# A change to a kernel

A Trainium2 kernel in Tile for eight cores. Each change is traced through the code before it is run; then its result is given, and at the end why.

## The inputs

From the reference program:

~~~python
D_MODEL = 1024
BATCH = 1
SEQ = 256
DEPTH = 2
CHUNK = 64
N_A_LAYERS = max(1, DEPTH // 2)
N_B_LAYERS = DEPTH - N_A_LAYERS
GLA_HEADS = 4
GLA_DK = D_MODEL // 2 // GLA_HEADS
GLA_DV = D_MODEL // GLA_HEADS
GLA_GATE_RANK = 16
GLA_GATE_TAU = 16.0
GLA_HK = GLA_HEADS * GLA_DK
GLA_HV = GLA_HEADS * GLA_DV
GLA_IN = 2 * GLA_HK + 2 * GLA_HV + GLA_GATE_RANK
DIFF_HEADS = 8
DIFF_DH = D_MODEL // (2 * DIFF_HEADS)
DIFF_DV = 2 * DIFF_DH
DIFF_QK = DIFF_HEADS * DIFF_DH
Q_BLOCK = 128
REL_BUCKETS = 32
REL_MAX_DIST = 128
MOE_GROUPS = 4
MOE_EXPERTS_PER_GROUP = 4
MOE_EXPERTS = MOE_GROUPS * MOE_EXPERTS_PER_GROUP
MOE_TOPK = 2
MOE_FF = D_MODEL // 2
DEEPNORM_ALPHA = (2.0 * DEPTH) ** 0.25
DEEPNORM_BETA = (8.0 * DEPTH) ** -0.25
LN_EPS = 1e-5
NEG_INF = -1e30
kernel_name = 'hybrid_gla_diffattn_hmoe_yoco'
_drawn_inputs = setup_float32
def setup_float32(seed: int = 0) -> dict:
    key = jax.random.key(0)
    ks = jax.random.split(key, 24)
    def nrm(k, shape, scale):
        return jax.random.normal(k, shape, jnp.float32) * scale
    D = D_MODEL
    return {
        'x': nrm(ks[0], (BATCH, SEQ, D), 1.0),
        'a_w_in': nrm(ks[1], (N_A_LAYERS, D, GLA_IN), D ** -0.5),
        'a_w_gate2': nrm(ks[2], (N_A_LAYERS, GLA_GATE_RANK, GLA_HK), GLA_GATE_RANK ** -0.5),
        'a_b_gate': nrm(ks[3], (N_A_LAYERS, GLA_HK), 0.1),
        'a_g_norm': 1.0 + nrm(ks[4], (N_A_LAYERS, GLA_HV), 0.02),
        'a_w_out': nrm(ks[5], (N_A_LAYERS, GLA_HV, D), GLA_HV ** -0.5 * DEEPNORM_BETA),
        'kv_w': nrm(ks[6], (D, 2 * DIFF_QK + DIFF_HEADS * DIFF_DV), D ** -0.5),
        'b_w_q': nrm(ks[7], (N_B_LAYERS, D, 2 * DIFF_QK), D ** -0.5),
        'b_lam_q1': nrm(ks[8], (N_B_LAYERS, DIFF_DH), 0.1),
        'b_lam_k1': nrm(ks[9], (N_B_LAYERS, DIFF_DH), 0.1),
        'b_lam_q2': nrm(ks[10], (N_B_LAYERS, DIFF_DH), 0.1),
        'b_lam_k2': nrm(ks[11], (N_B_LAYERS, DIFF_DH), 0.1),
        'b_g_sub': 1.0 + nrm(ks[12], (N_B_LAYERS, DIFF_DV), 0.02),
        'b_w_out': nrm(ks[13], (N_B_LAYERS, DIFF_HEADS * DIFF_DV, D), (DIFF_HEADS * DIFF_DV) ** -0.5 * DEEPNORM_BETA),
        'rel_table': nrm(ks[14], (REL_BUCKETS, DIFF_HEADS), 0.2),
        'moe_w_group': nrm(ks[15], (DEPTH, D, MOE_GROUPS), D ** -0.5),
        'moe_b_group': nrm(ks[16], (DEPTH, MOE_GROUPS), 0.01),
        'moe_w_router': nrm(ks[17], (DEPTH, D, MOE_EXPERTS), D ** -0.5),
        'moe_b_router': nrm(ks[18], (DEPTH, MOE_GROUPS, MOE_EXPERTS_PER_GROUP), 0.01),
        'moe_w_gate': nrm(ks[19], (DEPTH, MOE_EXPERTS, D, MOE_FF), D ** -0.5),
        'moe_w_up': nrm(ks[20], (DEPTH, MOE_EXPERTS, D, MOE_FF), D ** -0.5),
        'moe_w_down': nrm(ks[21], (DEPTH, MOE_EXPERTS, MOE_FF, D), MOE_FF ** -0.5 * DEEPNORM_BETA),
        'ln_g': 1.0 + nrm(ks[22], (DEPTH, 2, D), 0.02),
        'ln_b': nrm(ks[23], (DEPTH, 2, D), 0.02),
    }
def setup_float32(seed=0):
    import zlib
    import numpy as np
    out = dict(_drawn_inputs(seed))
    spreads = {}
    factors = {'a_b_gate': 4.601,
     'a_g_norm': 7.799,
     'b_lam_k1': 8.0,
     'b_lam_q2': 8.0,
     'b_g_sub': 8.0,
     'moe_b_group': 7.457,
     'moe_b_router': 7.872}
    for name, (base, spread) in spreads.items():
        noise = np.random.default_rng([zlib.crc32(name.encode()), seed]).standard_normal(out[name].shape)
        drawn = base * np.exp(spread * noise) if base else spread * noise
        out[name] = jnp.asarray(drawn.astype(out[name].dtype))
    for name, factor in factors.items():
        out[name] = (out[name] * factor).astype(out[name].dtype)
    return out
def setup_inputs():
    return {k: jnp.asarray(v).astype(jnp.bfloat16) for k, v in setup_float32(0).items()}
~~~

## The kernel

This version passes the check below. Parts that the changes do not touch are left out, as marked.

~~~python
import math
import numpy as np
import concourse.bass as bass
from concourse import mybir
BF = mybir.dt.bfloat16
F32 = mybir.dt.float32
I32 = mybir.dt.int32
ALU = mybir.AluOpType
ACT = mybir.ActivationFunctionType
AX = mybir.AxisListType
G = [list(range(8))]
R8 = ("core_a", "core_b", "hbm")
# ... lines 13 to 15 left out
LAMBDA_INIT = 0.8 - 0.6 * math.exp(-0.3)
# ... lines 17 to 25 left out
        "moe_w_gate": (None, R8, None, None),
        "moe_w_up": (None, R8, None, None),
        "moe_w_down": (None, R8, None, None),
    }
def rel_bucket_of(rel):
    n = abs(rel)
    base = 16 if rel > 0 else 0
    if n < 8:
        return base + n
    large = 8
    for i, edge in enumerate(BUCKET_EDGES):
        if n >= edge:
            large = 9 + i
    return base + min(large, 15)
BUCKET_EDGES = (12, 16, 23, 32, 46, 64, 91)
C_ID, C_TRI, C_PRE, C_IOTA, C_CH, C_PM, C_U, C_END = 0, 128, 256, 384, 672, 680, 808, 872
B_E, B_SJ, B_END = 0, 384, 512
def const_block():
    c = np.zeros((128, C_END), np.float32)
    p = np.arange(128)
    c[:, C_ID:C_ID + 128] = np.eye(128)
    c[:, C_TRI:C_TRI + 128] = (p[:, None] > p[None, :]) & (p[:, None] // 64 == p[None, :] // 64)
    c[:, C_PRE:C_PRE + 128] = p[:, None] <= p[None, :]
    slot = np.arange(288) + 1
    c[:, C_IOTA:C_IOTA + 288] = np.where(slot <= 256, slot, 512)[None, :]
    c[:, C_CH:C_CH + 2] = p[:, None] // 64 == np.arange(2)[None, :]
    c[p, C_PM + ((p // 16) % 4) * 32 + (p // 64) * 16 + p % 16] = 1.0
    for u in range(2):
        c[p, C_U + u * 32 + u * 16 + p % 16] = 1.0
    return c
def short_block():
    c = np.zeros((32, B_END), np.float32)
    for idx in range(383):
        c[rel_bucket_of(idx - 255), B_E + idx] = 1.0
    p = np.arange(128)
    c[(p // 16) % 4, B_SJ + p] = 1.0
    return c
def sel_block():
    p = np.arange(128)
    key = (p // 64) * 16 + p % 16
    return (key[:, None] == key[None, :]).astype(np.float32) / 1024.0
def kernel(tc, ins, outs):
    import ml_dtypes
    nc = tc.nc
    out = outs[0]
    pid_s = nc.sync.partition_id()
    pid_v = nc.vector.partition_id()
    pid_g = nc.gpsimd.partition_id()
    head = nc.sync.snap(pid_s // 2)
    cst_d = nc.inline_tensor(const_block().astype(ml_dtypes.bfloat16), name="cst_d")
    sht_d = nc.inline_tensor(short_block().astype(ml_dtypes.bfloat16), name="sht_d")
    sel_d = nc.inline_tensor(sel_block(), name="sel_d")
    sync_dep = mybir.DependencyInfo(mybir.DependencyClass.Sync, mybir.DependencyReason.DATA)
    from contextlib import ExitStack
# ... lines 80 to 86 stand in the diff
        def T(name, shape, dt=BF):
# ... lines 88 to 95 stand in the diff
            dma(out=x_sb[:, t, :], in_=ins["x"][0, t * 128:(t + 1) * 128, :])
        cst = T("cst", [128, C_END])
        nc.scalar.dma_start(out=cst[:], in_=cst_d[:, :])
        ident = cst[:, C_ID:C_ID + 128]
        w_in = ins["a_w_in"][0].rearrange("(k p) f -> p k f", p=128)
        wlr = T("wlr", [128, 8, 16])
        dma(out=wlr[:], in_=w_in[:, :, 3072:3088])
        wk = T("wk_w", [128, 8, 128])
        dma(out=wk[:], in_=w_in[:, :, bass.ds(head * 128 + 512, 128)])
        wv = T("wv_w", [128, 8, 256])
        dma(out=wv[:], in_=w_in[:, :, bass.ds(head * 256 + 1024, 256)])
        wr = T("wr_w", [128, 8, 128])
        dma(out=wr[:], in_=w_in[:, :, bass.ds(pid_s * 128 + 2048, 128)])
        wq = T("wq_w", [128, 8, 128])
        dma(out=wq[:], in_=w_in[:, :, bass.ds(head * 128, 128)])
        wo = [T(f"wo{l}", [128, 1024]) for l in range(2)]
        dma(out=wo[0][:], in_=ins["a_w_out"][0])
        gdma = nc.gpsimd.dma_start
# ... lines 114 to 133 stand in the diff
        for i, n in enumerate(("b_lam_q1", "b_lam_k1", "b_lam_q2", "b_lam_k2")):
# ... lines 135 to 143 stand in the diff
            dma(after, out=rw[:, l, :, 4:20], in_=ins["moe_w_router"][l].rearrange("(k c) e -> c k e", c=128))
        ewg = [[T(f"ewg{l}{e}", [128, 8, 512]) for e in range(2)] for l in range(2)]
        ewu = [[T(f"ewu{l}{e}", [128, 8, 512]) for e in range(2)] for l in range(2)]
        ewd = [[T(f"ewd{l}{e}", [128, 4, 1024]) for e in range(2)] for l in range(2)]
        def moe_pieces(l):
            out_ = []
            for e in range(2):
                for dst, n in ((ewg[l][e], "moe_w_gate"), (ewu[l][e], "moe_w_up")):
                    src = ins[n][l, e].rearrange("(k p) f -> p k f", p=128)
                    for h in range(2):
                        out_.append((dst[:, h * 4:(h + 1) * 4, :], src[:, h * 4:(h + 1) * 4, :]))
            for e in range(2):
                src = ins["moe_w_down"][l, e].rearrange("(k p) f -> p k f", p=128)
                for h in range(2):
                    out_.append((ewd[l][e][:, h * 2:(h + 1) * 2, :], src[:, h * 2:(h + 1) * 2, :]))
            return out_
        pieces = [moe_pieces(l) for l in range(2)]
        def load_pieces(l, n, after=None):
            for _ in range(n):
                dst, src = pieces[l].pop(0)
# ... lines 164 to 179 stand in the diff
        onesq2 = T("onesq2", [128, 128])
        nc.vector.memset(onesq2[:], 1.0 / 128.0)
        copy_rr = [0]
# ... lines 183 to 202 stand in the diff
            for k in range(8):
                nc.tensor.transpose(pt[:, k * 128:(k + 1) * 128], x_sb[:, t, k * 128:(k + 1) * 128], ident)
            for hf in range(2):
                evac(xT[:, hf * 4:hf * 4 + 4, t * 128:(t + 1) * 128],
                     pt[:, hf * 512:(hf + 1) * 512].rearrange("p (k t) -> p k t", k=4))
        lrT = T("lrT", [17, 256])
        nc.vector.memset(lrT[:], 1.0)
        p0 = bank()
        for k in range(8):
            mm(p0[0:16, 0:256], lhsT=wlr[:, k, :], rhs=xT[:, k, :], start=(k == 0), stop=(k == 7))
        nc.vector.tensor_copy(lrT[0:16, :], p0[0:16, 0:256])
# ... lines 214 to 250 stand in the diff
        rt = T("rt", [128, 256], F32)
# ... lines 252 to 257 stand in the diff
        Sb = T("Sb", [128, 4, 256])
        for c in range(4):
            t, lo = c // 2, (c % 2) * 64
            sp = bank()
            mm(sp[:, 0:256], lhsT=kd[lo:lo + 64, t * 128:(t + 1) * 128], rhs=vs[lo:lo + 64, t, :], start=True, stop=True)
            if c == 0:
                nc.vector.tensor_copy(S[:, c, :], sp[:, 0:256])
            else:
                nc.vector.scalar_tensor_tensor(S[:, c, :], S[:, c - 1, :], dec[:, c:c + 1], sp[:, 0:256], op0=ALU.mult, op1=ALU.add)
            nc.scalar.copy(Sb[:, c, :], S[:, c, :])
        op_ = bank()
        for c in range(4):
            for hf in range(2):
                mm(op_[:, hf * 256 + c * 64:hf * 256 + c * 64 + 64], lhsT=Sb[:, c, hf * 128:(hf + 1) * 128],
                   rhs=qT[:, c * 64:(c + 1) * 64], start=True, stop=True)
        osq = T("osq", [128, 512])
        nc.scalar.activation(osq[:], op_[:], ACT.Square)
        half = nc.vector.snap(pid_v % 2)
        og = T("og", [128, 256])
        nc.vector.scalar_tensor_tensor(og[:], op_[:, bass.ds(half * 256, 256)], gnh[:, 0:1], sr[:], op0=ALU.mult, op1=ALU.mult)
        rstd = T("rstd", [128, 2], F32)
        rsd = T("rsd", [128, 2], F32)
        def rms(nh, ones):
            b = bank()
            for t in range(2):
                for hf in range(nh):
                    mm(b[:, t:t + 1], lhsT=osq[:, hf * 256 + t * 128:hf * 256 + t * 128 + 128], rhs=ones[:, 0:1],
                       start=(hf == 0), stop=(hf == nh - 1))
            nc.scalar.activation(rsd[:], b[:, 0:2], ACT.Sqrt, bias=eps_t[:])
            nc.vector.reciprocal(rstd[:], rsd[:])
        rms(2, onesq)
        ybuf = T("ybuf", [128, 2, 1024])
        recv = T("recv", [128, 2, 1024])
        def outproj(og_t, w):
            for t in range(2):
                for hf in range(2):
                    b = bank()
# ... lines 295 to 313 stand in the diff
                    n += cc.remote_dma_broadcast_einops(
                        recv[:, t, :], ybuf[:, t, :], remote_sem=cc.sems[0],
                        rearrange="R (S i) f -> S (R i) f", sizes=dict(S=8, i=16))
                cc.wait_inc(cc.sems[0], n, acquire=[recv[:]])
            for u in range(2):
                for g in range(4):
                    c0 = (g % 2) * 512 + u * 256
                    mm(b[g * 32:(g + 1) * 32, 0:256], lhsT=cst[:, C_U + u * 32:C_U + u * 32 + 32],
                       rhs=recv[:, g // 2, c0:c0 + 256], start=False, stop=(u == 1), tile_position=(0, g * 32))
            return b
        hb = T("hb", [128, 256])
        h32 = T("h32", [128, 256], F32)
        zf = T("zf", [128, 256], F32)
        zu = T("zu", [128, 256], F32)
        zs = T("zs", [128, 256], F32)
        st2 = T("st2", [128, 2], F32)
        lnt = T("lnt", [128, 4], F32)
        def owner_ln(i, b):
            z = b[:, 0:256]
            nc.scalar.activation(zs[:], z, ACT.Square, accum_out=st2[:, 1:2])
# ... lines 334 to 347 stand in the diff
        def transpose_h():
# ... lines 349 to 358 stand in the diff
            for j in range(4):
                for hf in range(2):
                    k = j * 2 + hf
                    mm(b[0:32, 0:20], lhsT=hT[:, hf, j * 32:(j + 1) * 32],
                       rhs=rw[:, l, k, :], start=False, stop=(k == 7))
            gm = wk_.tile([32, 8], F32, name="gm")
            ngm, gs, rg, nm, es_, rs = (gm[:, k:k + 1] for k in range(6))
            nc.vector.tensor_reduce(ngm, b[0:32, 0:4], axis=AX.X, op=ALU.max, negate=True)
            ge = wk_.tile([32, 4], F32, name="ge")
            nc.scalar.activation(ge[:], b[0:32, 0:4], ACT.Exp, bias=ngm, accum_out=gs)
            pen = wk_.tile([32, 4], F32, name="pen")
            nc.vector.tensor_scalar(pen[:], b[0:32, 0:4], ngm, 1e30, op0=ALU.add, op1=ALU.mult)
            em = wk_.tile([32, 16], F32, name="em")
            nc.vector.tensor_tensor(em[:].rearrange("p (g e) -> p g e", g=4), b[0:32, 4:20].rearrange("p (g e) -> p g e", g=4),
                                    pen[:].unsqueeze(2).to_broadcast([32, 4, 4]), op=ALU.add)
            nc.vector.tensor_reduce(nm, em[:], axis=AX.X, op=ALU.max, negate=True)
            m8 = wk_.tile([32, 8], F32, name="m8")
            nc.vector.max(m8[:], em[:])
            nc.vector.reciprocal(rg, gs)
            ex = wk_.tile([32, 16], F32, name="ex")
            nc.scalar.activation(ex[:], em[:], ACT.Exp, bias=nm)
# ... lines 380 to 387 stand in the diff
                    n += cc.remote_dma_broadcast_einops(
                        hall[:, t, :], hb[t * 64:(t + 1) * 64, :], remote_sem=cc.sems[0],
# ... lines 390 to 395 stand in the diff
                    rearrange="R (t i) (S e) -> S (R i) t e", sizes=dict(S=8, t=2, i=16, e=2))
                cc.wait_inc(cc.sems[0], n, acquire=[hall[:]])
                cc.wait_inc(cc.sems[1], m, acquire=[w2[:]])
        iota = cst[:, C_IOTA:C_IOTA + 288]
        posm = T("posm", [128, 4], F32)
        w2h = T("w2h", [128, 4], F32)
        P_ = T("P_", [128, 2, 2 * 96])
        Pw = T("Pw", [128, 2, 2 * 96])
        PwT = T("PwT", [128, 2, 256])
        xe = xT
        hd = T("hd", [128, 2, 4, 96])
        tg = T("tg", [128, 2, 384], F32)
        tu = T("tu", [128, 2, 384], F32)
# ... lines 409 to 414 stand in the diff
            it = iota[:, r * C:(r + 1) * C]
            Pv = P_[:, :, 0:2 * C]
            Pwv = Pw[:, :, 0:2 * C]
            for t in range(2):
                nc.vector.tensor_tensor(Pv[:, t, :].rearrange("p (e s) -> p e s", e=2), it.unsqueeze(1).to_broadcast([128, 2, C]),
                                        posm[:, 2 * t:2 * t + 2].unsqueeze(2).to_broadcast([128, 2, C]), op=ALU.is_equal)
                nc.gpsimd.tensor_tensor(Pwv[:, t, :].rearrange("p (e s) -> p e s", e=2), Pv[:, t, :].rearrange("p (e s) -> p e s", e=2),
                                        w2h[:, 2 * t:2 * t + 2].unsqueeze(2).to_broadcast([128, 2, C]), op=ALU.mult)
            kb = 512 // (2 * C)
            for q in range(8 // kb):
                b = bank()
                for kk in range(kb):
                    k = q * kb + kk
                    for t in range(2):
                        mm(b[:, kk * 2 * C:(kk + 1) * 2 * C], lhsT=hall[:, t, k * 128:(k + 1) * 128],
                           rhs=Pv[:, t, :], start=(t == 0), stop=(t == 1))
                evac(xe[:, q * kb:(q + 1) * kb, 0:2 * C], b[:, 0:kb * 2 * C].rearrange("p (k s) -> p k s", k=kb))
            for e in range(2):
                gb = []
                for w in (ewg[l][e], ewu[l][e]):
                    b = bank()
                    for m in range(4):
                        for k in range(8):
                            mm(b[:, m * C:(m + 1) * C], lhsT=w[:, k, m * 128:(m + 1) * 128], rhs=xe[:, k, e * C:(e + 1) * C],
                               start=(k == 0), stop=(k == 7))
                    gb.append(b[:, 0:4 * C])
                tgv, tuv = tg[:, e, 0:4 * C], tu[:, e, 0:4 * C]
                nc.scalar.activation(tgv, gb[0], ACT.Tanh, scale=0.5)
                nc.vector.scalar_tensor_tensor(tuv, tgv, 1.0, gb[0], op0=ALU.add, op1=ALU.mult)
                nc.vector.tensor_tensor(hd[:, e, :, 0:C], tuv.rearrange("p (m s) -> p m s", m=4),
                                        gb[1].rearrange("p (m s) -> p m s", m=4), op=ALU.mult)
                if e == 0:
                    b = bank(BF, 1024)
                    if two:
                        for t in range(2):
                            nc.tensor.transpose(b[:, t * 128:(t + 1) * 128], Pwv[:, t, :], ident)
                        nc.scalar.copy(PwT[:, 0, :], b[:, 0:256])
                    else:
                        for ee in range(2):
                            for t in range(2):
                                nc.tensor.transpose(b[0:C, ee * 256 + t * 128:ee * 256 + (t + 1) * 128], Pwv[:, t, ee * C:(ee + 1) * C], ident)
                        nc.scalar.copy(PwT[0:C, :, :].rearrange("p e t -> p (e t)"), b[0:C, 0:512])
            if two:
                for hf in range(2):
                    b = bank()
                    for m in range(4):
                        for e in range(2):
                            mm(b[e * 64:(e + 1) * 64, :], lhsT=hd[:, e, m, 0:C], rhs=ewd[l][e][:, m, hf * 512:(hf + 1) * 512],
                               start=(m == 0), stop=(m == 3))
                    evac(ye[:, 0, hf * 512:(hf + 1) * 512], b[:])
            else:
                for e in range(2):
                    for hf in range(2):
                        b = bank()
                        for m in range(4):
                            mm(b[0:C, :], lhsT=hd[:, e, m, 0:C], rhs=ewd[l][e][:, m, hf * 512:(hf + 1) * 512],
                               start=(m == 0), stop=(m == 3))
                        evac(ye[0:C, e, hf * 512:(hf + 1) * 512], b[0:C, :])
            for t in range(2):
                for hf in range(2):
                    b = bank()
                    cols = slice(hf * 512, (hf + 1) * 512)
                    if two:
                        mm(b[:], lhsT=PwT[:, 0, t * 128:(t + 1) * 128], rhs=ye[:, 0, cols], start=True, stop=True)
                    else:
                        for e in range(2):
# ... lines 481 to 487 stand in the diff
            C = CAPS[l]
            w2f = w2[:].rearrange("p t e -> p (t e)")
            mask = wk_.tile([128, 4], BF, name="mask")
            nc.vector.tensor_scalar(mask[:], w2f, 0.0, None, op0=ALU.is_gt)
            nc.vector.tensor_scalar(w2h[:], w2f, 0.5, None, op0=ALU.mult)
# ... lines 493 to 506 stand in the diff
                with tc.If(n > r * C):
                    moe_round(l, r)
# ... lines 509 to 556 stand in the diff
            n = cc.remote_dma_broadcast_einops(hTa[:], hT[:].rearrange("p h t -> p (h t)"), remote_sem=cc.sems[0], repeat="R p f -> S p R f")
            cc.wait_inc(cc.sems[0], n, acquire=[hTa[:]])
        hv = hTa[:].rearrange("p r (h j t i) -> p h j t r i", h=2, t=2, j=4)
        def hblk(k):
            return hv[:, k % 2, k // 2]
        qkb = []
        for which in range(2):
            b = bank()
            for k in range(8):
                mm(b[:, 0:256], lhsT=wqk[:, k, 2 * which:2 * which + 2, :], rhs=hblk(k), start=(k == 0), stop=(k == 7))
            qkb.append(b)
# ... lines 568 to 575 stand in the diff
            mm(b[:, 0:256], lhsT=wav[:, k, :], rhs=hblk(k), start=(k == 0), stop=(k == 7))
        vT = T("vT", [128, 256])
        nc.scalar.copy(vT[:], b[:, 0:256])
        b = bank(BF, 1024)
        for t in range(2):
# ... lines 581 to 625 stand in the diff
            ns = [cc.remote_dma_broadcast_einops(
                hall[:, t, :], hb[t * 64:(t + 1) * 64, :], remote_sem=cc.sems[t],
                repeat="R (j i) f -> S (R i) (j f)", sizes=dict(j=4, i=16, f=256)) for t in range(2)]
            for t in range(2):
                cc.wait_inc(cc.sems[t], ns[t], acquire=[hall[:, t, :]])
        for t in range(2):
            nc.sync.dma_start(out=ov[t], in_=hall[:, t, :])
~~~

## The check

Each version is built for the chip and then run in the instruction-level simulator with its race detector on. The run must end, and the outputs must be finite and agree with the reference within bounds. A version can fail by a data race, a semaphore race, a deadlock, NaN or inf, wrong values, a read of memory that it has not written, or a refusal by the build. The simulator fills memory that was never written with NaN and refuses most reads of bytes that still belong to an earlier tile. Tile gives a tile its slot at its first write; tiles of one tag take their slots in the order in which the code first writes them, while other ready work may be reordered; a deadlock over slots is found when the kernel is built. The race detector takes semaphore waits and drains, with what follows from them, as order. Queue order serves between TensorE's matmuls and transposes, except in the row-tile case below; on another engine it does not order a compute instruction's write after an earlier compute instruction's read, whatever the distance. It also counts as data races, when nothing orders them, two engines on one PSUM bank and 32-partition quadrant, reads included; two matmuls from different row tiles of one tiling mode into one bank and quadrant; and two Pool instructions in which different Q7 cores both read or both write the same 16 partitions, the cores being counted from each operand's start partition. A wait on an engine's compute instruction covers its earlier compute instructions. Most reads of SBUF or PSUM bytes last written under another tensor's name are refused, padding included.

## Change 1, to the kernel above

~~~diff
--- before.py
+++ after.py
@@ -80,7 +80,8 @@
     with ExitStack() as es:
         sb = es.enter_context(tc.sbuf_pool(name="sb", bufs=1))
         wk_ = es.enter_context(tc.sbuf_pool(name="wk", bufs=2))
-        ps = es.enter_context(tc.psum_pool(name="ps", bufs=8))
+        ps = es.enter_context(tc.psum_pool(name="ps", bufs=7))
+        pz = es.enter_context(tc.psum_pool(name="pz", bufs=1))
         dr = es.enter_context(tc.tile_pool(name="dr", bufs=1, space=bass.MemoryType.DRAM))
         def bank(dt=F32, cols=512):
             return ps.tile([128, cols], dt, name="bank", tag="bank")
@@ -88,8 +89,8 @@
             return sb.tile(shape, dt, name=name)
         def dma(after=None, **kw):
             d = nc.sync.dma_start(**kw)
-            if after is not None:
-                tc.add_manual_dep(d.ins, after.ins.name, sync_dep)
+            for g in after or ():
+                tc.add_manual_dep(d.ins, g.ins.name, sync_dep)
             return d
         x_sb = T("x_sb", [128, 2, 1024])
         for t in range(2):
@@ -114,20 +115,23 @@
         wg2 = T("wg2", [17, 128])
         gdma(out=wg2[0:16, :], in_=ins["a_w_gate2"][0])
         gdma(out=wg2[16:17, :], in_=ins["a_b_gate"][:, :])
+        lnp = T("lnp", [4, 2, 4, 256])
+        for i, n in enumerate(("ln_g", "ln_b")):
+            gdma(out=lnp[:, i, :, :], in_=ins[n][:, :, :].rearrange("l s (j f) -> j (l s) f", j=4))
+        sht = T("sht", [32, B_END])
+        gdma(out=sht[:], in_=sht_d[:, :])
         gn = T("gn", [128, 1])
         gdma(out=gn[:], in_=ins["a_g_norm"][:, :].rearrange("o p -> p o"))
+        sel = T("sel", [128, 128], F32)
+        gdma(out=sel[:], in_=sel_d[:, :])
         xo = T("xo", [128, 256])
         for t in range(2):
             for j in range(4):
                 gdma(out=xo[t * 64 + j * 16:t * 64 + j * 16 + 16, :],
                      in_=ins["x"][0, bass.ds(pid_g * 16 + t * 128, 16), j * 256:(j + 1) * 256])
-        sht = T("sht", [32, B_END])
-        gdma(out=sht[:], in_=sht_d[:, :])
-        sel = T("sel", [128, 128], F32)
-        gdma(out=sel[:], in_=sel_d[:, :])
-        lnp = T("lnp", [4, 2, 4, 256])
-        for i, n in enumerate(("ln_g", "ln_b")):
-            gdma(out=lnp[:, i, :, :], in_=ins[n][:, :, :].rearrange("l s (j f) -> j (l s) f", j=4))
+        rb = T("rb", [1, 2, 20])
+        gdma(out=rb[:, :, 0:4], in_=ins["moe_b_group"][:, :].unsqueeze(0))
+        gdma(out=rb[:, :, 4:20], in_=ins["moe_b_router"][:, :, :].rearrange("l g e -> l (g e)").unsqueeze(0))
         tcol = T("tcol", [32, 1])
         gdma(out=tcol[:], in_=ins["rel_table"][:, :])
         lamv = T("lamv", [128, 4, 64])
@@ -135,9 +139,6 @@
             gdma(out=lamv[:, i, :], in_=ins[n][:, :].to_broadcast([128, 64]))
         gsub = T("gsub", [128, 1])
         gdma(out=gsub[:], in_=ins["b_g_sub"][:, :].rearrange("o p -> p o"))
-        rb = T("rb", [1, 2, 20])
-        gdma(out=rb[:, :, 0:4], in_=ins["moe_b_group"][:, :].unsqueeze(0))
-        gdma(out=rb[:, :, 4:20], in_=ins["moe_b_router"][:, :, :].rearrange("l g e -> l (g e)").unsqueeze(0))
         rw = T("rw", [128, 2, 8, 20])
         def load_rw(l, after=None):
             dma(after, out=rw[:, l, :, 0:4], in_=ins["moe_w_group"][l].rearrange("(k c) e -> c k e", c=128))
@@ -164,16 +165,17 @@
                 dma(after, out=dst, in_=src)
         wqk = T("wqk", [128, 8, 4, 64])
         wav = T("wav", [128, 8, 128])
-        def load_attn(after=None):
-            kvw = ins["kv_w"][:, :].rearrange("(k p) f -> p k f", p=128)
-            qw = ins["b_w_q"][0].rearrange("(k p) f -> p k f", p=128)
+        kvw = ins["kv_w"][:, :].rearrange("(k p) f -> p k f", p=128)
+        qw = ins["b_w_q"][0].rearrange("(k p) f -> p k f", p=128)
+        def load_attn_qk(after=None):
             for i, (src, base) in enumerate(((qw, 0), (qw, 512), (kvw, 0), (kvw, 512))):
                 dma(after, out=wqk[:, :, i, :], in_=src[:, :, bass.ds(pid_s * 64 + base, 64)])
+        def load_attn_v(after=None):
             dma(after, out=wav[:], in_=kvw[:, :, bass.ds(pid_s * 128 + 1024, 128)])
             dma(after, out=wo[1][:], in_=ins["b_w_out"][0])
         load_rw(0)
-        load_pieces(0, 4)
-        ones_bf = T("ones_bf", [128, 128])
+        load_pieces(0, 3)
+        ones_bf = T("ones_bf", [128, 512])
         nc.vector.memset(ones_bf[:], 1.0)
         onesq = T("onesq", [128, 128])
         nc.vector.memset(onesq[:], 1.0 / 256.0)
@@ -183,20 +185,26 @@
         def evac(dst, src):
             copy_rr[0] ^= 1
             if copy_rr[0]:
-                nc.vector.tensor_copy(dst, src)
-            else:
-                nc.scalar.copy(dst, src)
+                return nc.vector.tensor_copy(dst, src)
+            return nc.scalar.copy(dst, src)
         mm = nc.tensor.matmul
         eps_t = T("eps_t", [128, 1], F32)
         nc.vector.memset(eps_t[:], EPS)
         scr = T("scr", [128, 1], F32)
         pinned = tc.keep_in_program_order
-        def table(f):
-            pinned(nc.scalar.activation(scr[:], eps_t[:], f))
+        order_dep = mybir.DependencyInfo(mybir.DependencyClass.NoSync, mybir.DependencyReason.DATA)
+        def table(f, behind=None):
+            a = nc.scalar.activation(scr[:], eps_t[:], f)
+            if behind is None:
+                pinned(a)
+            else:
+                tc.add_manual_dep(a.ins, behind.ins.name, order_dep)
         def warm(n):
             b = bank()
             for _ in range(n):
-                pinned(mm(b[:], lhsT=ident, rhs=cst[:, 0:512], start=True, stop=True))
+                pinned(mm(b[:], lhsT=ones_bf[:, 0:128], rhs=ones_bf[:], start=True, stop=True))
+        table(ACT.Softplus)
+        warm(7)
         xT = T("xT", [128, 8, 256])
         for t in range(2):
             pt = bank(BF, 1024)
@@ -214,37 +222,35 @@
         zp = bank()
         for t in range(2):
             mm(zp[:, t * 128:(t + 1) * 128], lhsT=lrT[:, t * 128:(t + 1) * 128], rhs=wg2[:], start=True, stop=True)
-        za = T("za", [128, 256], F32)
-        nc.scalar.activation(za[:], zp[:, 0:256], ACT.Abs)
-        nc.scalar.activation(za[:], za[:], ACT.Exp, scale=-1.0)
-        zl = T("zl", [128, 256], F32)
-        nc.scalar.activation(zl[:], za[:], ACT.Ln, bias=1.0)
         la = T("la", [128, 256])
-        nc.vector.scalar_tensor_tensor(la[:], zp[:, 0:256], 0.0, zl[:], op0=ALU.min, op1=ALU.subtract)
+        sp_ = nc.scalar.activation(la[:], zp[:, 0:256], ACT.Softplus, scale=-1.0)
+        table(ACT.Exp, sp_)
+        kd = T("kd", [128, 256])
+        kp = bank()
+        for t in range(2):
+            for k in range(8):
+                mm(kp[:, t * 128:(t + 1) * 128], lhsT=xT[:, k, t * 128:(t + 1) * 128], rhs=wk[:, k, :], start=(k == 0), stop=(k == 7))
+        vs = T("vs", [128, 2, 256])
+        vp = bank()
+        for t in range(2):
+            for k in range(8):
+                mm(vp[:, t * 256:(t + 1) * 256], lhsT=xT[:, k, t * 128:(t + 1) * 128], rhs=wv[:, k, :], start=(k == 0), stop=(k == 7))
+        nc.scalar.copy(vs[:].rearrange("p t v -> p (t v)"), vp[:])
         cp = bank()
         for t in range(2):
             mm(cp[:, t * 128:(t + 1) * 128], lhsT=cst[:, C_TRI:C_TRI + 128], rhs=la[:, t * 128:(t + 1) * 128], start=True, stop=True)
             mm(cp[:, 256 + 2 * t:258 + 2 * t], lhsT=la[:, t * 128:(t + 1) * 128], rhs=cst[:, C_CH:C_CH + 2], start=True, stop=True)
         ek = T("ek", [128, 260], F32)
-        nc.scalar.activation(ek[:], cp[:, 0:260], ACT.Exp, scale=1.0 / 16.0)
+        nc.scalar.activation(ek[:], cp[:, 0:260], ACT.Exp, scale=-1.0 / 16.0)
         dec = ek[:, 256:260]
-        kd = T("kd", [128, 256])
-        kp = bank()
-        for t in range(2):
-            for k in range(8):
-                mm(kp[:, t * 128:(t + 1) * 128], lhsT=xT[:, k, t * 128:(t + 1) * 128], rhs=wk[:, k, :], start=(k == 0), stop=(k == 7))
         nc.vector.tensor_tensor(kd[:], kp[:, 0:256], ek[:, 0:256], op=ALU.mult)
-        vs = T("vs", [128, 2, 256])
-        vp = bank()
-        for t in range(2):
-            for k in range(8):
-                mm(vp[:, t * 256:(t + 1) * 256], lhsT=xT[:, k, t * 128:(t + 1) * 128], rhs=wv[:, k, :], start=(k == 0), stop=(k == 7))
-        nc.scalar.copy(vs[:].rearrange("p t v -> p (t v)"), vp[:])
-        qT = T("qT", [128, 256])
-        qp = bank()
-        for k in range(8):
-            mm(qp[:, 0:256], lhsT=wq[:, k, :], rhs=xT[:, k, :], start=(k == 0), stop=(k == 7))
-        nc.scalar.mul(qT[:], qp[:, 0:256], 128.0 ** -0.5)
+        lng = T("lng", [128, 4, 256])
+        lnb = T("lnb", [128, 4, 256])
+        for i, dst in enumerate((lng, lnb)):
+            for hf in range(2):
+                b = bank()
+                pinned(mm(b[:], lhsT=sht[0:4, B_SJ:B_SJ + 128], rhs=lnp[:, i, hf * 2:hf * 2 + 2, :], start=True, stop=True))
+                pinned(evac(dst[:, hf * 2:hf * 2 + 2, :].rearrange("p a f -> p (a f)"), b[:]))
         rp = bank()
         for k in range(8):
             mm(rp[:, 0:256], lhsT=wr[:, k, :], rhs=xT[:, k, :], start=(k == 0), stop=(k == 7))
@@ -252,6 +258,11 @@
         nc.scalar.activation(rt[:], rp[:, 0:256], ACT.Tanh, scale=0.5)
         sr = T("sr", [128, 256], F32)
         nc.vector.scalar_tensor_tensor(sr[:], rt[:], 1.0, rp[:, 0:256], op0=ALU.add, op1=ALU.mult)
+        qT = T("qT", [128, 256])
+        qp = bank()
+        for k in range(8):
+            mm(qp[:, 0:256], lhsT=wq[:, k, :], rhs=xT[:, k, :], start=(k == 0), stop=(k == 7))
+        nc.scalar.mul(qT[:], qp[:, 0:256], 128.0 ** -0.5)
         gnh = T("gnh", [128, 1], F32)
         nc.scalar.mul(gnh[:], gn[:], 0.5)
         S = T("S", [128, 4, 256], F32)
@@ -295,19 +306,19 @@
                     mm(b[:], lhsT=og_t[:, t * 128:(t + 1) * 128], rhs=w[:, hf * 512:(hf + 1) * 512], start=True, stop=True)
                     dst = ybuf[:, t, hf * 512:(hf + 1) * 512]
                     if hf == 0:
-                        nc.vector.tensor_scalar(dst, b[:], rstd[:, t:t + 1], None, op0=ALU.mult)
+                        v_ = nc.vector.tensor_scalar(dst, b[:], rstd[:, t:t + 1], None, op0=ALU.mult)
                     else:
-                        last = nc.scalar.activation(dst, b[:], ACT.Copy, scale=rstd[:, t:t + 1])
-            return last
+                        a_ = nc.scalar.activation(dst, b[:], ACT.Copy, scale=rstd[:, t:t + 1])
+            return v_, a_
         alphaI = T("alphaI", [128, 128], F32)
         nc.vector.tensor_scalar(alphaI[:], ident, ALPHA, None, op0=ALU.mult)
         xo32 = T("xo32", [128, 256], F32)
         nc.gpsimd.tensor_copy(xo32[:], xo[:])
-        def to_owner(res, nwarm=6):
-            b = bank()
+        def residual(res):
+            b = pz.tile([128, 512], F32, name="zb")
             mm(b[:, 0:256], lhsT=alphaI[:], rhs=res, start=True, stop=False)
-            table(ACT.Sqrt)
-            warm(nwarm)
+            return b
+        def to_owner(b):
             with tc.collective(replica_groups=G, shared_outs=[recv[:]], sems=1) as cc:
                 n = 0
                 for t in range(2):
@@ -334,14 +345,16 @@
             nc.vector.tensor_scalar(zf[:], z, 1.0, 0.0, op0=ALU.mult, op1=ALU.add, accum_out=st2[:, 0:1])
             s = bank()
             mm(s[:, 0:2], lhsT=sel[:], rhs=st2[:], start=True, stop=True)
-            mean, var, sd, rs = (lnt[:, k:k + 1] for k in range(4))
+            var, sd, rs = (lnt[:, k:k + 1] for k in range(3))
+            mean = lnt[:, 3:4]
             nc.vector.tensor_copy(mean, s[:, 0:1])
             nc.vector.scalar_tensor_tensor(var, mean, mean, s[:, 1:2], op0=ALU.mult, op1=ALU.subtract, reverse1=True)
-            nc.scalar.activation(sd, var, ACT.Sqrt, bias=eps_t[:])
-            table(ACT.Exp)
+            sq = nc.scalar.activation(sd, var, ACT.Sqrt, bias=eps_t[:])
+            if i < 3:
+                table(ACT.Exp, sq)
             nc.vector.scalar_tensor_tensor(zu[:], zf[:], mean, lng[:, i, :], op0=ALU.subtract, op1=ALU.mult)
             nc.vector.reciprocal(rs, sd)
-            nc.vector.scalar_tensor_tensor(hb[:], zu[:], rs, lnb[:, i, :], op0=ALU.mult, op1=ALU.add)
+            gates["hb"] = nc.vector.scalar_tensor_tensor(hb[:], zu[:], rs, lnb[:, i, :], op0=ALU.mult, op1=ALU.add)
             if i < 3:
                 nc.vector.scalar_tensor_tensor(h32[:], zu[:], rs, lnb[:, i, :], op0=ALU.mult, op1=ALU.add)
         hT = T("hT", [128, 2, 128])
@@ -349,10 +362,12 @@
             b = bank(BF, 1024)
             for hf in range(2):
                 nc.tensor.transpose(b[:, hf * 128:(hf + 1) * 128], hb[:, hf * 128:(hf + 1) * 128], cst[:, C_PM:C_PM + 128])
-            nc.vector.tensor_copy(hT[:].rearrange("p h t -> p (h t)"), b[:, 0:256])
+            gates["hT"] = nc.vector.tensor_copy(hT[:].rearrange("p h t -> p (h t)"), b[:, 0:256])
         hall = T("hall", [128, 2, 1024])
         w2 = T("w2", [128, 2, 2], F32)
         cmb = T("cmb", [32, 16], F32)
+        router_out = [None]
+        gates = {}
         def router(l):
             b = bank()
             mm(b[0:32, 0:20], lhsT=ones_bf[0:1, 0:32], rhs=rb[:, l, :], start=True, stop=False)
@@ -380,8 +395,8 @@
             ex2 = wk_.tile([32, 16], F32, name="ex2")
             nc.vector.scalar_tensor_tensor(ex2[:], em[:], m8[:, 1:2], ex[:], op0=ALU.is_ge, op1=ALU.mult, accum_out=es_)
             nc.vector.reciprocal(rs, es_)
-            nc.vector.tensor_scalar(cmb[:], ex2[:], rs, rg, op0=ALU.mult, op1=ALU.mult)
-        def gather_h(l):
+            router_out[0] = nc.vector.tensor_scalar(cmb[:], ex2[:], rs, rg, op0=ALU.mult, op1=ALU.mult)
+        def gather_h(l, on_cmb=None):
             with tc.collective(replica_groups=G, shared_outs=[hall[:], w2[:]], sems=2) as cc:
                 n = 0
                 for t in range(2):
@@ -390,6 +405,7 @@
                         repeat="R (j i) f -> S (R i) (j f)", sizes=dict(j=4, i=16, f=256))
                 transpose_h()
                 router(l)
+                gates["cmb"] = router_out[0]
                 warm(8)
                 m = cc.remote_dma_broadcast_einops(
                     w2[:], cmb[:], remote_sem=cc.sems[1],
@@ -409,6 +425,7 @@
         ye = T("ye", [128, 2, 1024])
         cnt_f = T("cnt_f", [128, 4], F32)
         cnt_i = T("cnt_i", [1, 1], I32)
+        tail = {}
         def moe_round(l, r):
             C = CAPS[l]
             two = C <= 64
@@ -481,7 +498,7 @@
                             mm(b[:], lhsT=PwT[0:C, e, t * 128:(t + 1) * 128], rhs=ye[0:C, e, cols], start=(e == 0), stop=(e == 1))
                     dst = ybuf[:, t, cols]
                     if r == 0:
-                        evac(dst, b[:])
+                        tail[hf] = evac(dst, b[:])
                     else:
                         nc.vector.tensor_tensor(dst, dst, b[:], op=ALU.add)
         def moe(l, loads):
@@ -493,14 +510,16 @@
             b = bank()
             mm(b[:, 0:2], lhsT=cst[:, C_PRE:C_PRE + 128], rhs=mask[:, 0:2], start=True, stop=True)
             mm(b[:, 2:4], lhsT=cst[:, C_PRE:C_PRE + 128], rhs=mask[:, 2:4], start=True, stop=False)
-            mm(b[:, 2:4], lhsT=ones_bf[:], rhs=mask[:, 0:2], start=False, stop=True)
-            mm(b[:, 4:6], lhsT=ones_bf[:], rhs=mask[:, 0:2], start=True, stop=False)
-            mm(b[:, 4:6], lhsT=ones_bf[:], rhs=mask[:, 2:4], start=False, stop=True)
+            mm(b[:, 2:4], lhsT=ones_bf[:, 0:128], rhs=mask[:, 0:2], start=False, stop=True)
+            mm(b[:, 4:6], lhsT=ones_bf[:, 0:128], rhs=mask[:, 0:2], start=True, stop=False)
+            mm(b[:, 4:6], lhsT=ones_bf[:, 0:128], rhs=mask[:, 2:4], start=False, stop=True)
             pos = nc.vector.tensor_tensor(posm[:], b[:, 0:4], mask[:], op=ALU.mult)
-            loads(pos)
             nc.vector.tensor_reduce(cnt_f[0:1, 0:1], b[0:1, 4:6], axis=AX.X, op=ALU.max)
             nc.vector.tensor_copy(cnt_i[:], cnt_f[0:1, 0:1])
             moe_round(l, 0)
+            z = residual(h32[:])
+            table(ACT.Sqrt, tail[1])
+            loads(tuple(tail.values()))
             n = nc.values_load(cnt_i[0:1, 0:1], engines=(mybir.EngineType.PE, mybir.EngineType.DVE, mybir.EngineType.Activation, mybir.EngineType.Pool),
                                min_val=0, max_val=256)
             def more(r):
@@ -509,48 +528,58 @@
                     if (r + 1) * C < 256:
                         more(r + 1)
             more(1)
-        g0 = outproj(og, wo[0])
-        load_pieces(0, 3, g0)
-        lng = T("lng", [128, 4, 256])
-        lnb = T("lnb", [128, 4, 256])
-        for i, dst in enumerate((lng, lnb)):
-            for hf in range(2):
-                b = bank()
-                mm(b[:], lhsT=sht[0:4, B_SJ:B_SJ + 128], rhs=lnp[:, i, hf * 2:hf * 2 + 2, :], start=True, stop=True)
-                evac(dst[:, hf * 2:hf * 2 + 2, :].rearrange("p a f -> p (a f)"), b[:])
+            return z
+        z = residual(xo32[:])
+        gs_ = outproj(og, wo[0])
+        load_pieces(0, 3, gs_)
+        Bt = T("Bt", [128, 256])
+        nc.gpsimd.memset(Bt[0:64, 192:256], -1e30)
         tb = T("tb", [32, 128])
-        nc.vector.tensor_copy(tb[:], tcol[:, 0:1].to_broadcast([32, 128]))
+        pinned(nc.vector.tensor_copy(tb[:], tcol[:, 0:1].to_broadcast([32, 128])))
         b = bank()
-        mm(b[:, 0:384], lhsT=tb[:], rhs=sht[0:32, B_E:B_E + 384], start=True, stop=True)
+        pinned(mm(b[:, 0:384], lhsT=tb[:], rhs=sht[0:32, B_E:B_E + 384], start=True, stop=True))
         trow = T("trow", [128, 384])
-        nc.scalar.copy(trow[:], b[:, 0:384])
+        pinned(nc.vector.tensor_copy(trow[:], b[:, 0:384]))
         td = dr.tile([128 * 384], BF, name="td")
         gdma(out=td[:].rearrange("(p f) -> p f", p=128), in_=trow[:])
-        Bt = T("Bt", [128, 256])
-        gdma(out=Bt[:], in_=td[127:127 + 128 * 383].rearrange("(p f) -> p f", p=128)[:, 0:256])
-        nc.vector.memset(Bt[0:64, 192:256], -1e30)
+        skew = td[127:127 + 128 * 383].rearrange("(p f) -> p f", p=128)
+        gdma(out=Bt[0:64, 0:192], in_=skew[0:64, 0:192])
+        gdma(out=Bt[64:128, :], in_=skew[64:128, 0:256])
         lt = T("lt", [128, 4], F32)
-        lj = T("lj", [128, 64], F32)
-        for i in range(2):
-            nc.vector.tensor_tensor(lj[:], lamv[:, 2 * i, :], lamv[:, 2 * i + 1, :], op=ALU.mult)
-            nc.vector.tensor_reduce(lt[:, i:i + 1], lj[:], axis=AX.X, op=ALU.add)
-        nc.scalar.activation(lt[:, 0:2], lt[:, 0:2], ACT.Exp)
+        lj = T("lj", [128, 2, 64], F32)
+        lv = lamv[:].rearrange("p (i two) d -> p i two d", two=2)
+        pinned(nc.vector.tensor_tensor(lj[:], lv[:, :, 0, :], lv[:, :, 1, :], op=ALU.mult))
+        pinned(nc.vector.tensor_reduce(lt[:, 0:2], lj[:], axis=AX.X, op=ALU.add))
+        gs2 = T("gs2", [128, 1], F32)
+        pinned(nc.vector.tensor_scalar(gs2[:], gsub[:], 1.0 - LAMBDA_INIT, None, op0=ALU.mult))
         lam = lt[:, 2:3]
-        nc.vector.tensor_tensor(lt[:, 3:4], lt[:, 0:1], lt[:, 1:2], op=ALU.subtract)
-        nc.vector.tensor_scalar(lam, lt[:, 3:4], LAMBDA_INIT, -1.0, op0=ALU.add, op1=ALU.mult)
-        gs2 = T("gs2", [128, 1], F32)
-        nc.scalar.mul(gs2[:], gsub[:], 1.0 - LAMBDA_INIT)
-        z = to_owner(xo32[:])
+        def finish_lambda():
+            nc.scalar.activation(lt[:, 0:2], lt[:, 0:2], ACT.Exp)
+            nc.vector.tensor_tensor(lt[:, 3:4], lt[:, 0:1], lt[:, 1:2], op=ALU.subtract)
+            nc.vector.tensor_scalar(lam, lt[:, 3:4], LAMBDA_INIT, -1.0, op0=ALU.add, op1=ALU.mult)
+        to_owner(z)
         owner_ln(0, z)
+        load_pieces(0, 2, (gates["hb"],))
         gather_h(0)
-        def loads0(ins_):
-            load_pieces(0, 5, ins_)
-            load_attn(ins_)
-            load_rw(1, ins_)
-        moe(0, loads0)
-        z = to_owner(h32[:])
+        finish_lambda()
+        load_pieces(0, 4, (gates["cmb"],))
+        load_attn_qk()
+        def loads0(g):
+            load_attn_v(g)
+            load_rw(1)
+            load_pieces(1, 2)
+        z = moe(0, loads0)
+        to_owner(z)
         owner_ln(1, z)
         transpose_h()
+        load_pieces(1, 10, (gates["hT"],))
+        sb_ = []
+        for t in range(2):
+            K = 128 * (t + 1)
+            b = bank()
+            pinned(mm(b[:, 0:2 * K].rearrange("p (s k) -> p s k", s=2), lhsT=ident,
+                      rhs=Bt[:, 256 - K:256].unsqueeze(1).to_broadcast([128, 2, K]), start=True, stop=False))
+            sb_.append(b)
         warm(6)
         hTa = T("hTa", [128, 8, 256])
         with tc.collective(replica_groups=G, shared_outs=[hTa[:]], sems=1) as cc:
@@ -568,8 +597,7 @@
         qa = T("qa", [128, 256])
         ka = T("ka", [128, 256])
         nc.scalar.mul(qa[:], qkb[0][:, 0:256], 0.125)
-        kai = nc.vector.tensor_copy(ka[:], qkb[1][:, 0:256])
-        load_pieces(1, 12, kai)
+        nc.vector.tensor_copy(ka[:], qkb[1][:, 0:256])
         va = T("va", [128, 2, 128])
         b = bank()
         for k in range(8):
@@ -581,45 +609,42 @@
             nc.tensor.transpose(b[:, t * 128:(t + 1) * 128], vT[:, t * 128:(t + 1) * 128], ident)
         nc.vector.tensor_copy(va[:].rearrange("p t v -> p (t v)"), b[:, 0:256])
         wT = T("wT", [128, 3, 128])
-        for t in range(2):
+        ob = bank()
+        for t in (1, 0):
             K = 128 * (t + 1)
-            off = 256 - K
-            pr = []
-            for s in range(2):
-                b = bank()
-                mm(b[:, 0:K], lhsT=qa[s * 64:(s + 1) * 64, t * 128:(t + 1) * 128], rhs=ka[s * 64:(s + 1) * 64, 0:K], start=True, stop=True)
-                sc = wk_.tile([128, 256], F32, name=f"sc{s}")
-                nc.vector.tensor_tensor(sc[:, 0:K], b[:, 0:K], Bt[:, off:256], op=ALU.add)
-                mx = wk_.tile([128, 4], F32, name=f"mx{s}")
-                nc.vector.tensor_reduce(mx[:, 0:1], sc[:, 0:K], axis=AX.X, op=ALU.max)
-                nc.vector.tensor_scalar(mx[:, 1:2], mx[:, 0:1], -1.0, None, op0=ALU.mult)
-                p = wk_.tile([128, 256], F32, name=f"pr{s}")
-                nc.scalar.activation(p[:, 0:K], sc[:, 0:K], ACT.Exp, bias=mx[:, 1:2], accum_out=mx[:, 2:3])
-                nc.vector.reciprocal(mx[:, 3:4], mx[:, 2:3])
-                pr.append((p, mx))
-            (p1, x1), (p2, x2) = pr
-            c2 = wk_.tile([128, 1], F32, name="c2")
-            nc.vector.tensor_tensor(c2[:], x2[:, 3:4], lam, op=ALU.mult)
-            nc.vector.tensor_scalar(p1[:, 0:K], p1[:, 0:K], x1[:, 3:4], None, op0=ALU.mult)
-            wb = wk_.tile([128, 256], BF, name="wb")
-            nc.vector.scalar_tensor_tensor(wb[:, 0:K], p2[:, 0:K], c2[:], p1[:, 0:K], op0=ALU.mult, op1=ALU.add)
-            b = bank(BF, 1024)
+            b = sb_[t]
+            for sc in range(2):
+                mm(b[:, sc * K:(sc + 1) * K], lhsT=qa[sc * 64:(sc + 1) * 64, t * 128:(t + 1) * 128],
+                   rhs=ka[sc * 64:(sc + 1) * 64, 0:K], start=False, stop=(sc == 1))
+            st = wk_.tile([128, 6], F32, name="st")
+            nc.vector.tensor_reduce(st[:, 0:2], b[:, 0:2 * K].rearrange("p (s k) -> p s k", s=2), axis=AX.X, op=ALU.max, negate=True)
+            pb = wk_.tile([128, 512], BF, name="pb")
+            for sc in range(2):
+                last_exp = nc.scalar.activation(pb[:, sc * K:(sc + 1) * K], b[:, sc * K:(sc + 1) * K], ACT.Exp,
+                                                bias=st[:, sc:sc + 1], accum_out=st[:, 2 + sc:3 + sc])
+            nc.vector.reciprocal(st[:, 4:6], st[:, 2:4])
+            dg = wk_.tile([128, 2, 128], BF, name="dg")
+            nc.vector.tensor_scalar(dg[:, 0, :], ident, st[:, 4:5], None, op0=ALU.mult)
+            nc.vector.tensor_scalar(dg[:, 1, :], ident, st[:, 5:6], lam, op0=ALU.mult, op1=ALU.mult)
+            b = bank()
             for kk in range(t + 1):
-                nc.tensor.transpose(b[:, kk * 128:(kk + 1) * 128], wb[:, kk * 128:(kk + 1) * 128], ident)
-            evac(wT[:, t:t + t + 1, :].rearrange("p a b -> p (a b)"), b[:, 0:K])
-        ob = bank()
-        mm(ob[:, 0:128], lhsT=va[:, 0, :], rhs=wT[:, 0, :], start=True, stop=True)
-        for kk in range(2):
-            mm(ob[:, 128:256], lhsT=va[:, kk, :], rhs=wT[:, 1 + kk, :], start=(kk == 0), stop=(kk == 1))
+                for sc in range(2):
+                    mm(b[:, kk * 128:(kk + 1) * 128], lhsT=pb[:, sc * K + kk * 128:sc * K + (kk + 1) * 128], rhs=dg[:, sc, :],
+                       start=(sc == 0), stop=(sc == 1))
+            nc.vector.tensor_copy(wT[:, t:t + t + 1, :].rearrange("p a b -> p (a b)"), b[:, 0:K])
+            for kk in range(t + 1):
+                mm(ob[:, t * 128:(t + 1) * 128], lhsT=va[:, kk, :], rhs=wT[:, t + kk, :], start=(kk == 0), stop=(kk == t))
+        table(ACT.Sqrt, last_exp)
         nc.scalar.activation(osq[:, 0:256], ob[:, 0:256], ACT.Square)
         rms(1, onesq2)
         nc.vector.tensor_scalar(og[:], ob[:, 0:256], gs2[:, 0:1], None, op0=ALU.mult)
-        g1 = outproj(og, wo[1])
-        z = to_owner(h32[:])
+        z = residual(h32[:])
+        gs_ = outproj(og, wo[1])
+        to_owner(z)
         owner_ln(2, z)
         gather_h(1)
-        moe(1, lambda ins_: None)
-        z = to_owner(h32[:])
+        z = moe(1, lambda g: None)
+        to_owner(z)
         owner_ln(3, z)
         ov = out[0].rearrange("(t p) d -> t p d", p=128)
         with tc.collective(replica_groups=G, shared_outs=[hall[:]], sems=2) as cc:
~~~

### Trace

1. Hunks in diff order.
   - `ps` goes from 8 to 7 bufs and a pool `pz` with 1 buf is added.
   - `dma` takes a tuple of gates.
   - The gpsimd loads of `lnp`, `sht`, `sel`, `rb` are reordered.
   - `load_attn` is split in two; `ones_bf` grows to [128,512]; the first piece load falls from 4 to 3.
   - `evac` returns its instruction; `table` gains `behind`; `warm` reads `ones_bf`; the Softplus table and `warm(7)` come first.
   - The gate becomes one Softplus; `kp`, `vp` move up, `qT` moves down; `lng`, `lnb` are built early.
   - `outproj` returns two instructions; `residual` writes a `zb` tile, `to_owner` takes it.
   - `owner_ln` renumbers `lnt`; `gates` and `router_out` record instructions.
   - `moe` calls `residual` and the loads after round 0.
   - `Bt` is filled by a memset and two DMAs; lambda is split.
   - Attention keeps the bias in two early banks `sb_`, accumulates both scores into one bank, and transposes through `dg`.

2. PSUM space. 7 tiles of `bank` and 1 of `zb`, each one 2 KiB bank, make 8 of 8 banks. It fits exactly.

3. Does the single `zb` slot block? The writers are `residual(xo32[:])`, the residual in `moe(0)`, `residual(h32[:])` after `rms(1, onesq2)`, and the one in `moe(1)`. Each earlier `zb` is last read in `owner_ln` 0, 1, 2 respectively, and each of those calls precedes the next residual in the code. The slot is free every time.

4. Is the `zb` accumulation preserved? `mm(b[:, 0:256], lhsT=alphaI[:], rhs=res, start=True, stop=False)` sets the bits of columns 0 to 255 in all four quadrants. The `to_owner` matmuls then use `start=False`, 128 rows of `cst`, and column positions 0, 32, 64, 96. No other tile shares the bank, so the later matmuls add. Their row position is always 0, so no row tiles differ.

5. Sign of the gate. Formerly `la` was min(z,0) minus ln(1+exp(-|z|)), that is log sigmoid. Now it is Softplus(-z), its negative, and `ek` takes `scale=-1.0 / 16.0`. The two negations cancel, for columns 256 to 259 (`dec`) as well.

6. Piece counts. `moe_pieces` gives 2·2·2 + 2·2 = 12. Layer 0 pops 3 + 3 + 2 + 4 = 12; layer 1 pops 2 + 10 = 12. No pop from an empty list, and no weight tile is left unloaded.

7. First writers. `ones_bf` and `eps_t` are memset before `warm(7)` and `table(ACT.Softplus)`. `gates = {}` runs before any call to `owner_ln`. In `lnt`, columns 0, 1, 2 are `var`, `sd`, `rs` and 3 is `mean`; each is written before it is read. Closed.

8. `Bt`. The memset covers rows 0-63, columns 192-255; the DMAs cover rows 0-63, columns 0-191, and rows 64-127, columns 0-255. Together these cover all 128 x 256 without overlap. The last byte of `skew` is element 127 + 128·383 - 1 = 49150, inside 49152. Every element of `td` is written from `trow`. The `-1e30` no longer comes after a DMA, but no DMA touches its cells, so the order does not matter.

9. Slots of tag `bank` in attention. First writes run: `sb_[0]`, `sb_[1]`, the warm bank, two of `qkb`, the `wav` bank, the `va` transpose bank, then for t = 1 the `wT` bank, `ob`, then for t = 0 another `wT` bank. At the eighth tile, `sb_[0]` and `sb_[1]` may be live, while the warm and `qkb` banks have finished or will finish without help from it. Slots come from a free pool, so `sb_[0]` being held until t = 0 blocks nothing. No cycle.

10. Score accumulation, bits. For t = 1, K = 256 and the bias matmul writes columns 0-511 with `start=True`; for t = 0, K = 128 and columns 0-255. Then
   `mm(b[:, sc * K:(sc + 1) * K], lhsT=qa[sc * 64:(sc + 1) * 64, ...], rhs=ka[sc * 64:(sc + 1) * 64, 0:K], start=False, stop=(sc == 1))`
   adds on set bits. The arithmetic is right: bias plus score. The identity times -1e30 stays finite.

11. Same line, row position. With sc = 0 the operands start at partition 0 and span 64 rows; with sc = 1 they start at partition 64 and span 64 rows. The array row position follows the operands' start partition, so these are two row tiles, 0 and 64, of the one 64-row mode. The output for both is all 128 partitions of `b = sb_[t]`, that is all four quadrants of one bank. For t = 1 the columns are 0-255 and 256-511; for t = 0 they are 0-127 and 128-255. Is disjointness of columns enough? The Trainium skill's PSUM page states that different row tiles may not access one PSUM bank at the same time, that software must synchronise them, and that a collision is by bank and quadrant whatever the address.

12. Does anything wait between the two? The matmuls are consecutive in the loop. The second needs `qa`, `ka` and the bias, all of which the first needs too. The reader `nc.vector.tensor_reduce(st[:, 0:2], ...)` comes after both, so no engine's reply to the first matmul can be what the second waits for. Between these two TensorE instructions there is only queue order, which the check does not accept across row tiles of one mode in one bank and quadrant. Before the change each `s` took its own `b = bank()`, so the pair never met in a bank. This pair is left unordered, for t = 1 first and again for t = 0.

13. Other row-tile pairs. The `kd[lo:lo + 64, ...]` matmuls alternate between rows 0 and 64 but take a fresh `sp = bank()` each. The `dg` matmuls use 128 rows, and so do those into `ob`. The bias matmul of `sb_` is a 128-row one, another mode. Only step 11's pair offends.

14. The `dg` arithmetic: `pb` block transposed times a diagonal of 1/sum, and of 1/sum times `lam`, where `lam` is negated by `op1=ALU.mult` with -1.0. Both accumulate in order with start at sc = 0 on their own columns; the finished group of kk = 0 is not reopened after kk = 1 clears bits. Values hold.

15. Weighing. Steps 2 to 10 and 14 close. Step 12 leaves two matmuls from different row tiles writing one bank and quadrant with no wait, on every schedule. No build refusal, slot cycle or unwritten read was found ahead of it. The forecast is a data race reported in the attention scores.

Verdict before the run: it fails with a data race (chance of passing: 4 in 100).

### Result

The version failed with a data race.

~~~text
concourse.bass_interp.WorkerRaceCondition: Worker process crashed during simulation: 1 (exit code 1), 2 (exit code 1), 3 (exit code 1), 4 (exit code 1), 5 (exit code 1), 6 (exit code 1), 7 (exit code 1), 8 (exit code 1)
Worker 1 raised bass_rust.PsumBankConflict: PSUM bank conflict (core 0): PE WRITE(bank_1389) and the earlier PE WRITE(bank_1389) both use PSUM bank 6, partitions 0-31, and nothing orders them: the earlier instruction is PE instruction #707 and engine PE is only synchronized with PE instructions through #689. PSUM collision: two Tensor Engine matmuls from different row tiles (stationary operands at SBUF partitions 0 and 64, tiling mode 64x128) write the same PSUM bank quadrant (partitions 0-127 and 0-127) without ordering. The PE array runs different row tiles of one tiling mode concurrently; o [cut]
Prior Instruction I-1443 :  PE Matmult wait:S[DVE_88]>=105 out=[dt.float32@bank_1389_set:[[512, 128], [1, 256]]] in=[dt.bfloat16@ka_1422_set:[[256, 64], [1, 256]], dt.bfloat16@qa_1421_set+128:[[256, 64], [1, 128]]] start_tensor_calc=False stop_tensor_calc=False tile_size=(64, 128) tile_position=(0, 0) ldweights=False  layer=timed_kernel
Current Instruction I-1444 :  PE Matmult out=[dt.float32@bank_1389_set+256:[[512, 128], [1, 256]]] in=[dt.bfloat16@ka_1422_set+16384:[[256, 64], [1, 256]], dt.bfloat16@qa_1421_set+16512:[[256, 64], [1, 128]]] start_tensor_calc=False stop_tensor_calc=True tile_size=(64, 128) tile_position=(64, 0) ldweights=False  update:S[PE_88]+=2 layer=timed_kernel
Prior Instruction Traceback:
File "kernel.py", line 617, in kernel
mm(b[:, sc * K:(sc + 1) * K], lhsT=qa[sc * 64:(sc + 1) * 64, t * 128:(t + 1) * 128],
Current Instruction Traceback:
File 
~~~

## Trying a fix

Steps 11 and 12 found this fault: I-1443 and I-1444 are the sc = 0 and sc = 1 score matmuls, tile positions (0, 0) and (64, 0) in mode 64x128, both writing `bank_1389`, which is `sb_[1]`. PE #707 is the earlier one. Full-row operands with one zeroed half keep the shared bank and need no wait.

~~~diff
--- before.py
+++ after.py
@@ -595,7 +595,10 @@
                 mm(b[:, 0:256], lhsT=wqk[:, k, 2 * which:2 * which + 2, :], rhs=hblk(k), start=(k == 0), stop=(k == 7))
             qkb.append(b)
-        qa = T("qa", [128, 256])
+        qa = T("qa", [128, 2, 256])
+        nc.vector.memset(qa[64:128, 0, :], 0.0)
+        nc.vector.memset(qa[0:64, 1, :], 0.0)
         ka = T("ka", [128, 256])
-        nc.scalar.mul(qa[:], qkb[0][:, 0:256], 0.125)
+        nc.scalar.mul(qa[0:64, 0, :], qkb[0][0:64, 0:256], 0.125)
+        nc.scalar.mul(qa[64:128, 1, :], qkb[0][64:128, 0:256], 0.125)
         nc.vector.tensor_copy(ka[:], qkb[1][:, 0:256])
         va = T("va", [128, 2, 128])
@@ -615,6 +618,6 @@
             b = sb_[t]
             for sc in range(2):
-                mm(b[:, sc * K:(sc + 1) * K], lhsT=qa[sc * 64:(sc + 1) * 64, t * 128:(t + 1) * 128],
-                   rhs=ka[sc * 64:(sc + 1) * 64, 0:K], start=False, stop=(sc == 1))
+                mm(b[:, sc * K:(sc + 1) * K], lhsT=qa[:, sc, t * 128:(t + 1) * 128],
+                   rhs=ka[:, 0:K], start=False, stop=(sc == 1))
             st = wk_.tile([128, 6], F32, name="st")
             nc.vector.tensor_reduce(st[:, 0:2], b[:, 0:2 * K].rearrange("p (s k) -> p s k", s=2), axis=AX.X, op=ALU.max, negate=True)
~~~

Both score matmuls now start at partition 0 and span 128 rows, like the bias matmul, so queue order serves for t = 1 and t = 0. The zero half adds nothing, since `ka` is finite. `qa` grows by 512 bytes per partition, less than the removed `sc` and `pr` tiles freed. No PSUM bank is added. What remains is a fault hidden behind the first one, chiefly the precision of the bf16 `dg` diagonals. Chance of passing: 88 in 100.

The patched version passed the check.

The run confirms that the outputs stay within bounds with zeroed halves, and that nothing hidden behind the first fault fails the check; the patched version was not run on a chip. This cures the fault: one row tile is left, so queue order serves. The shared bank, early bias and single reduction stay. Given up is the overlap of two 64-row tiles, which separate banks would have allowed. The printed code shows no second place to mend.

## Why change 1 failed

The deciding rule is in the message and on the Trainium skill's PSUM page: matmuls from different row tiles of one tiling mode must not write one bank and quadrant unordered. Before the change, a fresh `b = bank()` for each `s` kept the two row tiles apart.

The hazard is real on a chip too: that page records error 1004 at four or more fp32 columns per matmul, and here each writes 256 (on `t` = 0, 128). This kernel on a chip: not run.

The trace in hindsight. The forecast was right. Steps 11 and 12 decided it, and both hold; the failing run stopped at `t` = 1, the pair that step 12 put first.

That build reached simulation, which bears out step 9's finding of no slot cycle and step 2's fit of 8 banks. The first run stopped before the scores were used. The patched version keeps the gate, `Bt` and `dg` lines of steps 5, 8 and 14 and ran to the end within bounds, which bears those steps out for it, though no run tested them one by one.

To carry over. When a change merges matmuls whose operands start at different SBUF partitions, such as 0 and 64, into one PSUM tile, check whether they are different row tiles of one mode that write the same 32-partition quadrant with only queue order between them; disjoint columns in a bank do not separate them.
